# A change to a kernel

A Trainium2 kernel in raw Bass. Each change is traced through the code before it is run; then its result is given, and at the end why.

## The inputs

From the reference program:

~~~python
D_MODEL = 1024
BATCH = 1
SEQ = 512
DEPTH = 1
DEC_BATCH = 8
DEC_SEQ = 4
PAST_LEN = 4096
PAGE_SIZE = 128
CHUNK = 128
D_A = D_MODEL
H_A = 4
DH_A = D_A // H_A
D_RNN = D_MODEL
H_B = 8
BLK_B = D_RNN // H_B
CONV_W = 4
LRU_C = 8.0
N_GROUPS = 4
E_PER_GROUP = 8
N_EXPERTS = N_GROUPS * E_PER_GROUP
D_EXPERT = 256
TOP_K_INNER = 2
EPS = 1e-6
D_IN = 2 * D_A + D_RNN + 2 * D_MODEL
SPLITS = (D_A, 2 * D_A, 2 * D_A + D_RNN, 2 * D_A + D_RNN + D_MODEL)
kernel_name = 'hybrid_gmlp_rglru_hmoe_step'
_drawn_inputs = setup_inputs
def setup_inputs(seed: int = 0) -> dict:
    key = jax.random.key(seed)
    ks = jax.random.split(key, 32)
    f32 = jnp.float32
    nrm = lambda k, shape, scale: jax.random.normal(k, shape, f32) * scale
    a_c = jax.random.uniform(ks[10], (DEPTH, D_RNN), f32, 0.9, 0.999)
    a0 = a_c ** (1.0 / LRU_C)
    return {
        'x_prompt': nrm(ks[0], (BATCH, SEQ, D_MODEL), 1.0),
        'x_sample': nrm(ks[1], (DEC_BATCH, DEC_SEQ, D_MODEL), 1.0),
        'state_lru_h': nrm(ks[2], (DEPTH, DEC_BATCH, D_RNN), 0.5),
        'state_conv': nrm(ks[3], (DEPTH, DEC_BATCH, CONV_W - 1, D_RNN), 1.0),
        'norm1': 1.0 + nrm(ks[4], (DEPTH, D_MODEL), 0.05),
        'w_in': nrm(ks[5], (DEPTH, D_MODEL, D_IN), D_MODEL ** -0.5),
        'ln_g': 1.0 + nrm(ks[6], (DEPTH, D_A), 0.05),
        'ln_b': nrm(ks[7], (DEPTH, D_A), 0.05),
        'w_s': nrm(ks[8], (DEPTH, H_A, CHUNK, CHUNK), CHUNK ** -0.5),
        'b_s': 1.0 + nrm(ks[9], (DEPTH, H_A, CHUNK), 0.1),
        'conv_w': nrm(ks[11], (DEPTH, CONV_W, D_RNN), CONV_W ** -0.5),
        'conv_b': nrm(ks[12], (DEPTH, D_RNN), 0.02),
        'lru_lambda': jnp.log(a0) - jnp.log1p(-a0),
        'w_rg_a': nrm(ks[13], (DEPTH, H_B, BLK_B, BLK_B), BLK_B ** -0.5),
        'b_rg_a': nrm(ks[14], (DEPTH, H_B, BLK_B), 0.02),
        'w_rg_x': nrm(ks[15], (DEPTH, H_B, BLK_B, BLK_B), BLK_B ** -0.5),
        'b_rg_x': nrm(ks[16], (DEPTH, H_B, BLK_B), 0.02),
        'w_out': nrm(ks[17], (DEPTH, D_MODEL, D_MODEL), D_MODEL ** -0.5),
        'norm2': 1.0 + nrm(ks[18], (DEPTH, D_MODEL), 0.05),
        'w_route_group': nrm(ks[19], (DEPTH, D_MODEL, N_GROUPS), D_MODEL ** -0.5),
        'b_route_group': nrm(ks[20], (DEPTH, N_GROUPS), 0.01),
        'w_route_expert': nrm(ks[21], (DEPTH, D_MODEL, N_EXPERTS), D_MODEL ** -0.5),
        'b_route_expert': nrm(ks[22], (DEPTH, N_EXPERTS), 0.01),
        'w_gate': nrm(ks[23], (DEPTH, N_EXPERTS, D_MODEL, D_EXPERT), D_MODEL ** -0.5),
        'w_up': nrm(ks[24], (DEPTH, N_EXPERTS, D_MODEL, D_EXPERT), D_MODEL ** -0.5),
        'w_down': nrm(ks[25], (DEPTH, N_EXPERTS, D_EXPERT, D_MODEL), D_EXPERT ** -0.5),
        'norm_f': 1.0 + nrm(ks[26], (D_MODEL,), 0.05),
    }
def setup_inputs(seed=0):
    import zlib
    import numpy as np
    out = dict(_drawn_inputs(seed))
    spreads = {}
    factors = {'b_rg_a': 5.34, 'b_rg_x': 5.368, 'b_route_group': 8.0, 'b_route_expert': 3.867}
    for name, (base, spread) in spreads.items():
        noise = np.random.default_rng([zlib.crc32(name.encode()), seed]).standard_normal(out[name].shape)
        drawn = base * np.exp(spread * noise) if base else spread * noise
        out[name] = __import__('jax').numpy.asarray(drawn.astype(out[name].dtype))
    for name, factor in factors.items():
        out[name] = (out[name] * factor).astype(out[name].dtype)
    return out
~~~

## The kernel

This version passes the check below. Parts that the changes do not touch are left out, as marked.

~~~python
from contextlib import ExitStack
import concourse.bass as bass
from concourse import mybir
P = 128
D = 1024
KT = D // P
SEQ = 512
NT = SEQ // P
DB, DS = 8, 4
S = DB * DS
TA = SEQ + S
TILES = NT + 1
# ... lines 13 to 15 left out
NE = NG * EG
NL = NG + NE
FE = 256
CAP = 64
PAIRS = NE // 2
MAXCHUNK = -(-TA // CAP)
EXTRA = 2 * TA // CAP
HEAD = 12
TAIL = PAIRS - HEAD
XC_ = EXTRA + TAIL
# ... lines 26 to 37 left out
READ = (1, 0, 2, NT - 1)
# ... lines 39 to 43 left out
FIRST = 1
KEPT = HEAD - 1
GATED = 6
SWAP = range(7, PAIRS - 1)
N_EXTRA, N_ORDER = 1, 1 + EXTRA
N_NEED, N_COUNT, N_KEPT = N_ORDER + PAIRS, N_ORDER + PAIRS + 1, N_ORDER + PAIRS + 2
# ... lines 50 to 78 left out
def build(nc, x, wmix, wgate, chan, wst, bs, rows, wr, br, wmoe, y, vp, vs, st):
# ... lines 80 to 83 left out
    K = 1024
    BASE = -(-nc.sbuf_base // 64) * 64
    GU = KT * 512
    EW = GU + 2 * D
    wslot = [[at(f"wslot{q}{s}", (first + s * 24) * K, [P, EW]) for s in range(2)]
# ... lines 89 to 118 left out
    colh = at("colh", R_T + 2560, [P, 2, TILES, PAIRS], BF16)
    toks = at("toks", R_T + 2880, [P, 2, 2, TILES, 2, PAIRS], BF16)
    pick = at("pick", R_T + 4160, [P, 2, TILES, NE])
    rsk = at("rsk", R_T + 5440, [P, 3, 2, TILES, PAIRS], BF16)
# ... lines 123 to 127 left out
    R_E = R_W + 16 * K
    xg = at("xg", R_E, [P, D])
    xgT = at("xgT", R_E + 4 * K, [P, KT, P])
    yo = at("yo", R_E + 8 * K, [P, D])
    hs = at("hs", R_E + 12 * K, [P, FE])
    hm = at("hm", R_E + 13 * K, [P, FE])
    hT = at("hT", R_E + 14 * K, [P, 2, P])
# ... lines 135 to 145 left out
    ident = small("ident", [P, P])
    ones = small("ones", [P, P], F32)
# ... lines 148 to 215 left out
    rt = small("rt", [P, PAIRS])
    rtx = small("rtx", [P, XC_])
    idx = small("idx", [P, 2, PAIRS], U32)
# ... lines 219 to 222 left out
    warm = small("warm", [P, 1])
# ... lines 224 to 229 left out
    with ExitStack() as ctx:
        ps = ctx.enter_context(nc.psum_tensor("ps", [P, 8, 512], F32))
# ... lines 232 to 237 left out
        part_in = [[[sem(f"part{n}_in{q}{s}") for s in range(2)] for q in range(3)] for n in range(3)]
        ahead_in = sem("ahead_in")
        last_in = [sem("last_in0"), sem("last_in1")]
        last_gu_in = [sem("last_gu_in0"), sem("last_gu_in1")]
# ... lines 242 to 247 left out
        y_out = sem("y_out")
# ... lines 249 to 254 left out
        held = sem("held")
# ... lines 256 to 327 left out
        xgT_sb = sem("xgT_sb")
# ... lines 329 to 331 left out
        gu_mm = sem("gu_mm")
        silu_done = sem("silu_done")
        hm_ready = sem("hm_ready")
        hT_mm = sem("hT_mm")
        hT_sb = sem("hT_sb")
        pair_mm = sem("pair_mm")
        yo_sb = sem("yo_sb")
# ... lines 339 to 366 left out
        PARTS = ((0, GU // 2), (GU // 2, GU), (GU, EW))
        LAST_GU = ((GU // 2, 3 * GU // 4), (3 * GU // 4, GU))
        LAST_DOWN = ((GU, GU + D), (GU + D, EW))
# ... lines 370 to 372 left out
        PE_TILE, PE_BANK = NT - 1, 0
        LGB, TABB, TOTB, WARMB = (3, 3, 3, 3, 1), 0, 5, 2
        HT_BANK = (3, 2)
# ... lines 376 to 384 left out
        def _(sp_):
# ... lines 386 to 413 left out
            def expert_part(q, s, n, part):
                lo, hi = PARTS[part]
                e.dma_start(wslot[q][s][:, lo:hi], wmoe[n][:, lo:hi]).then_inc(part_in[part][q][s], 16)
            def next_units(j):
                for p in range(4):
                    e.wait_ge(lo_ready, j * 4 + (8 + p + 1))
                    e.sem_inc(held, 1)
                    e.wait_ge(sproj, j + 1)
                    e.sem_inc(held, 1)
                    e.dma_start(raw[:, p, :, :], wmix[bass.ds(j * 4 + (12 + p), 1)].rearrange("a p k c -> (a p) k c")).then_inc(raw_in[p], 16)
# ... lines 424 to 477 left out
            e.dma_start(at0[:], wmoe[0][:, GU // 2:GU].rearrange("p (n c) -> p n c", n=4)).then_inc(part_in[1][0][0], 16)
# ... lines 479 to 481 left out
            def refill_part(q, count, number, part):
                lo, hi = PARTS[part]
                e.wait_ge((gu_half, gu_mm, pair_mm)[part], count)
                e.sem_inc(held, 1)
                for s in range(2):
                    e.dma_start(wslot[q][s][:, lo:hi], wmoe[bass.ds(number + s, 1), :, lo:hi].rearrange(
                        "a p c -> (a p) c")).then_inc(part_in[part][q][s], 16)
# ... lines 489 to 491 left out
            for n in range(3):
                e.wait_ge(gu_first, n + 1)
                for s in range(2):
                    e.dma_start(wslot[0][s][:, n * 512:n * 512 + 512], wmoe[12 + s][:, n * 512:n * 512 + 512]).then_inc(first_in, 16)
            e.wait_ge(gu_half, 1)
            for s in range(2):
                e.dma_start(wslot[0][s][:, 1536:2048], wmoe[12 + s][:, 1536:2048]).then_inc(part_in[0][0][s], 16)
            e.wait_ge(gu_mm, 1)
            e.dma_start(wslot[0][1][:, GU // 2:GU], wmoe[7][:, GU // 2:GU]).then_inc(part_in[1][0][1], 16)
# ... lines 501 to 506 left out
            nx = e.value_load(nxi[0:1, 0:1], min_val=0, max_val=EXTRA)
# ... lines 508 to 511 left out
            def further(count, m):
                refill(2, count, e.value_load(nxi[0:1, bass.ds(m + N_EXTRA, 1)], min_val=0, max_val=NE - 2))
            need = e.value_load(nxi[0:1, N_NEED:N_NEED + 1], min_val=0, max_val=1)
            with e.If(need > 0):
                further(HEAD, 0)
            with e.If(nx > 1):
                with e.Fori(1, nx) as m:
                    further(m + HEAD, m)
            refill(2, nx + HEAD, order(14))
            def last_half(lo, hi, signals):
                for s in range(2):
                    e.dma_start(wslot[0][s][:, lo:hi], wmoe[NE - 2 + s][:, lo:hi]).then_inc(signals[s], 16)
            e.wait_ge(gu_half, nx + (HEAD + 1))
            e.sem_inc(held, 1)
            last_half(*PARTS[0], part_in[0][0])
            e.wait_ge(gu_mm, nx + (HEAD + 1))
            e.sem_inc(held, 1)
            last_half(*LAST_GU[0], part_in[1][0])
            last_half(*LAST_GU[1], last_gu_in)
            e.wait_ge(pair_mm, nx + (HEAD + 1))
            e.sem_inc(held, 1)
            last_half(*LAST_DOWN[0], part_in[2][0])
            last_half(*LAST_DOWN[1], last_in)
            e.wait_ge(pair_mm, nx + (PAIRS - 2))
            e.sem_inc(held, 1)
# ... lines 537 to 540 left out
            e.wait_ge(y_out, nx * 16 + 16 * PAIRS)
            e.sem_inc(held, 1)
# ... lines 543 to 553 left out
        def _(g):
            own = Steps(g, pool_s)
            g.memset(bdiag[:], 0.0).then_inc(masks, 1)
            own.then(g.memset(ident[:], 0.0))
            g.affine_select(out=ident[:], in_=ident[:], compare_op=ALU.not_equal, fill=1.0, base=0,
# ... lines 559 to 566 left out
            g.memset(ones[:], 1.0).then_inc(masks, 1)
# ... lines 568 to 584 left out
            with g.Fori(1, KT) as j:
                g.wait_ge(gates_mm, FIRST + j)
                g.dma_start(gw[:], wgate[bass.ds(j, 1)].rearrange("a p w c -> (a p) w c")).then_inc(gw_in, 16)
            g.wait_ge(unit_done, STEPS)
            def gather_at(offsets):
                g.indirect_dma_start(
                    out=xg[:, :], out_offset=None, in_=xnd,
                    in_offset=bass.IndirectOffsetOnAxis(ap=offsets, axis=0),
                    bounds_check=TA - 1, oob_is_err=False).then_inc(xg_in, 16)
            def gather(table, column, count):
                g.tensor_copy(colg[:], table[:, 0, column]).then_inc(colg_copied, 1)
                g.wait_ge(colg_copied, count)
                g.sem_inc(held, 1)
                gather_at(colg[:, 0:1])
            def scatter_at(offsets):
                g.indirect_dma_start(
                    out=ytok, out_offset=bass.IndirectOffsetOnAxis(ap=offsets, axis=0),
                    in_=yo[:, :], in_offset=None, bounds_check=2 * TA - 1, oob_is_err=False).then_inc(y_out, 16)
            def scatter(table, column, count):
                g.wait_ge(yo_sb, FIRST + count)
                g.sem_inc(held, 1)
                g.tensor_copy(coly[:], table[:, 1, column]).then_inc(coly_copied, 1)
                g.wait_ge(coly_copied, count)
                g.sem_inc(held, 1)
# ... lines 609 to 614 left out
            scatter_at(idx[:, 1, PAIRS - 1:PAIRS])
            g.wait_ge(xgT_mm, FIRST + 1)
            gather(idx, slice(1, 2), 1)
            def rows_of_passes(a, b):
                with g.Fori(a, b) as G:
                    g.wait_ge(xgT_mm, FIRST + G + 2)
                    g.sem_inc(held, 1)
                    gather(idx, bass.ds(G + 2, 1), G + 2)
                    scatter(idx, bass.ds(G, 1), G + 1)
            rows_of_passes(0, SWAP[0] - 2)
            g.wait_ge(swapped, 1)
            rows_of_passes(SWAP[0] - 2, HEAD - 2)
            g.wait_ge(extra_ready, 1)
            nx = g.value_load(nxi[0:1, 0:1], min_val=0, max_val=EXTRA)
            for n in (HEAD - 2, HEAD - 1):
                g.wait_ge(xgT_mm, FIRST + n + 2)
                gather(idxx, slice(n + 2 - HEAD, n + 3 - HEAD), n + 2)
                scatter(idx, slice(n, n + 1), n + 1)
            with g.Fori(0, nx + (TAIL - 2)) as m:
                g.wait_ge(xgT_mm, FIRST + m + (HEAD + 2))
                g.sem_inc(held, 1)
                gather(idxx, bass.ds(m + 2, 1), m + (HEAD + 2))
                scatter(idxx, bass.ds(m, 1), m + (HEAD + 1))
            g.wait_ge(yo_sb, FIRST + nx + (PAIRS - 1))
            g.sem_inc(held, 1)
            scatter_at(idx[:, 1, PAIRS - 2:PAIRS - 1])
        @block.scalar
        def _(a):
            own = Steps(a, act_s)
            for first_one in (sproj_sb, xr_ev, u_ev, ga_ev, gates_ev, yo_sb, hT_sb):
                a.sem_inc(first_one, FIRST)
            def split_hi(n, slot, hslot, count):
                a.wait_ge(raw_in[slot], count)
                a.activation(WH[hslot], raw[:, slot, :, :].rearrange("p k c -> p (k c)"),
                             ACT.Copy).then_inc(hi_ready, 1)
            def v_hi(n):
# ... lines 651 to 653 left out
                a.activation(VH[n % 4], raw[:, n % RAW, :, :].rearrange("p k c -> p (k c)"),
                             ACT.Copy).then_inc(hi_ready, 1)
            a.wait_ge(ss_ready, 1)
            own.then(a.activation(rstd[:], ss[:], ACT.Sqrt))
            def x_hi(t):
                for b in range(2):
                    a.wait_ge(xT_ready, 2 * t + b + 1)
                    a.activation(xh[:, 4 * b:4 * b + 4, t * P:(t + 1) * P],
                                 ps[:, TB[2 * t + b], :].rearrange("p (k c) -> p k c", k=4), ACT.Copy).then_inc(xh_ready, 1)
# ... lines 663 to 666 left out
            def x_root(t):
                r = rowsof(t)
                a.wait_ge(sq_ready, 2 * t + 1)
                a.activation(rstd[0:r, t:t + 1], ss[0:r, t:t + 1], ACT.Sqrt, scale=1.0 / D, bias=eps[0:r, :]).then_inc(sq_ready, 1)
# ... lines 671 to 689 left out
            a.activation(t8[:, 1, :], t8[:, 0, :], ACT.Exp, scale=-1.0).then_inc(ex_out, 1)
            def v_rows_out(half, tiles):
                c = slice(half * 512, half * 512 + 512)
# ... lines 693 to 698 left out
            a.activation(sp[:], ps[:, v_banks(0)[1], :], ACT.Copy).then_inc(vsum, 1)
# ... lines 700 to 707 left out
            a.activation(sp[:], ps[:, v_banks(1)[1], :], ACT.Copy).then_inc(vsum, 1)
# ... lines 709 to 713 left out
            with a.Fori(0, KT) as j:
# ... lines 715 to 719 left out
                a.activation(sp[:], ps[:, 6, :], ACT.Copy).then_inc(sproj_sb, 1)
# ... lines 721 to 723 left out
                a.activation(XR[:, 3:3 + SEQ], ps[:, 0, :], ACT.Copy).then_inc(xr_ev, 1)
                a.wait_ge(sproj_T, FIRST + j + 1)
                a.activation(sq[:].rearrange("p u s -> p (u s)"), ps[:, 7, 0:4 * S], ACT.Copy).then_inc(sq_sb, 1)
                a.wait_ge(sq_sb, j + 1)
                a.activation(XR[:, 3 + SEQ:XRW].rearrange("p (b s) -> p b s", b=DB)[:, :, 3:7],
                             sq[:, 0, :].rearrange("p (b s) -> p b s", b=DB), ACT.Copy).then_inc(xr_ev, 1)
# ... lines 730 to 732 left out
                a.activation(U[:, 0:SEQ], ps[:, 1, :], ACT.Copy).then_inc(u_ev, 1)
                a.activation(smp(U), sq[:, 1, :], ACT.Copy).then_inc(u_ev, 1)
# ... lines 735 to 739 left out
                a.activation(GA[:, 0:SEQ], ps[:, 2, :], ACT.Tanh, scale=0.5).then_inc(ga_ev, 1)
                a.activation(smp(GA), sq[:, 2, :], ACT.Tanh, scale=0.5).then_inc(ga_ev, 1)
                a.wait_ge(u_poly, j + 1)
                a.activation(U1[:], U1[:], ACT.Tanh, scale=GELU_K).then_inc(u_tanh, 1)
                a.wait_ge(gates_mm, FIRST + j + 1)
                for w, T in ((0, TR), (1, TI)):
                    b = hb[:, bass.ds(j, 1), w]
                    a.activation(T[:, 0:SEQ], ps[:, 4 + w, :], ACT.Tanh, scale=0.5, bias=b).then_inc(gates_ev, 1)
                    a.activation(smp(T), ps[:, 7, (4 + w) * S:(5 + w) * S], ACT.Tanh, scale=0.5, bias=b).then_inc(gates_ev, 1)
                cp, cn = csp[:, bass.ds(j, 1), 0], csp[:, bass.ds(j, 1), 1]
                a.wait_ge(gates_ev, FIRST + j * 4 + 4)
                a.activation(A[:], TR[:], ACT.Exp, scale=cp, bias=cp).then_inc(a_ready, 1)
                a.activation(TR[:], TR[:], ACT.Tanh, scale=cn, bias=cn).then_inc(a_ready, 1)
# ... lines 753 to 756 left out
                a.activation(ps[:, 3, :], ps[:, 3, :], ACT.Tanh, scale=0.5).then_inc(gb_ev, 1)
                a.activation(gbs[:], sq[:, 3, :], ACT.Tanh, scale=0.5).then_inc(gb_ev, 1)
# ... lines 759 to 767 left out
            def xT2_copy(count, k):
                a.wait_ge(xT2_mm, count)
                a.activation(xn2T[:, k:k + 2, :], ps[:, 6, :].rearrange("p (k c) -> p k c", k=2), ACT.Copy).then_inc(xT2_sb[0], 1)
            def by_tokens(count, bank, lo, hi):
                a.wait_ge(lgT_mm, count)
                a.activation(sp[:, lo:hi], ps[:, bank, lo:hi], ACT.Copy).then_inc(lgT_sb, 1)
            for m in range(2 * UNITS_O):
# ... lines 775 to 780 left out
                if m in (5, 8):
                    if m == 8:
                        a.wait_ge(vfold, 3)
                    a.activation(sp[:], ps[:, O_ROWS[m // 8], :], ACT.Copy).then_inc(vsum, 1)
# ... lines 785 to 809 left out
            a.activation(xn2T[:, 4:KT, 0:P], ps[:, 6, :].rearrange("p (k c) -> p k c", k=4), ACT.Copy).then_inc(xT2_sb[0], 1)
# ... lines 811 to 814 left out
            for cleared in (xg, yo):
                a.activation(cleared[:], x1[:, 0, :], ACT.Copy, scale=0.0).then_inc(zeroed, 1)
# ... lines 817 to 820 left out
            def expert_pass(G, scale):
                a.activation(warm[:], ones[:, 0:1], ACT.Silu)
                a.wait_ge(gu_mm, G + 1)
                a.activation(hs[:], ps[:, 2, 0:FE], ACT.Silu, scale=scale).then_inc(silu_done, 1)
                for f in range(2):
                    a.wait_ge(hT_mm, G * 2 + (f + 1))
                    a.activation(hT[:, f, :], ps[:, HT_BANK[f], 0:P], ACT.Copy).then_inc(hT_sb, 1)
                a.wait_ge(pair_mm, G + 1)
                a.wait_ge(y_out, G * 16 + 16)
                a.activation(yo[:], ps[:, 6:8, :].rearrange("p b c -> p (b c)"), ACT.Copy).then_inc(yo_sb, 1)
            a.wait_ge(rt_ready, 1)
            expert_pass(0, rt[:, 0:1])
            with a.Fori(1, SWAP[0]) as G:
                expert_pass(G, rt[:, bass.ds(G, 1)])
            a.wait_ge(swapped, 1)
            with a.Fori(SWAP[0], HEAD) as G:
                expert_pass(G, rt[:, bass.ds(G, 1)])
            a.wait_ge(nx_ready, 1)
            a.wait_ge(extra_ready, 2)
            nx = a.value_load(nxi[0:1, 0:1], min_val=0, max_val=EXTRA)
            with a.Fori(0, nx + (TAIL - 1)) as m:
                expert_pass(m + HEAD, rtx[:, bass.ds(m, 1)])
            a.wait_ge(gate_rows_mm, 2)
# ... lines 844 to 850 stand in the diff
                r = rowsof(t)
                if t == NT:
                    a.wait_ge(sample_mm, 1)
                    rows_ = ps[0:S, SAMPLE_BANK:SAMPLE_BANK + 2, :].rearrange("p b c -> p (b c)")
                elif t == PE_TILE:
                    a.wait_ge(tile_mm, 1)
                    rows_ = ps[:, PE_BANK:PE_BANK + 2, :].rearrange("p b c -> p (b c)")
                else:
                    a.wait_ge(added[t], 1)
                    rows_ = x1[:, t, :]
                a.wait_ge(n2_sq, 2 * TILES + n)
                a.activation(junk3[0:r, :], rows_, ACT.Square, accum_out=ss[0:r, t:t + 1]).then_inc(n2_sq, 1)
                a.wait_ge(n2_sq, 2 * TILES + n + 1)
                a.activation(rstd[0:r, t:t + 1], ss[0:r, t:t + 1], ACT.Sqrt, scale=1.0 / D, bias=eps[0:r, :]).then_inc(fin_sq, 1)
        @block.vector
        def _(d):
            own = Steps(d, dve_s)
            for first_one in (conv_done, ya_done, merged, xgT_sb, hm_ready):
                d.sem_inc(first_one, FIRST)
# ... lines 870 to 879 left out
            def x_lo(t):
                for b in range(2):
                    d.wait_ge(xh_ready, 2 * t + b + 1)
                    part = slice(4 * b, 4 * b + 4), slice(t * P, t * P + P)
# ... lines 884 to 927 left out
            def router_constants():
                d.wait_ge(masks, 8)
                own.then(d.tensor_tensor_scan(iota[:], ones[:], ones[:], 0.0, ALU.mult, ALU.add))
                own.then(d.tensor_scalar(iota[:], iota[:], -1.0, None, ALU.add))
                d.tensor_scalar(caps[:], iota[:, 1:MAXCHUNK], float(CAP), None, ALU.mult)
# ... lines 933 to 939 left out
                own.then(d.tensor_scalar(slots[:, CAP:P], slots[:, CAP:P], ODD - CAP, None, ALU.add))
# ... lines 941 to 946 left out
                d.tensor_tensor(halves2[:], ident[:, 0:NL], ident[:, CAP:CAP + NL], ALU.add)
                own.then(d.memset(mcnt[:], 0.0))
                d.tensor_copy(onesb[:], ones[:])
# ... lines 950 to 985 left out
            def convolution(j):
                col = lambda c, n=1: ch[:, bass.ds(j, 1), c:c + n].rearrange("p a c -> p (a c)")
# ... lines 988 to 1000 left out
                sj = so[:, bass.ds(j, 1), :].rearrange("p a c -> p (a c)")
                d.tensor_copy(sj[:, 9:12], XR[:, SEQ:SEQ + 3])
                d.tensor_copy(sj[:, 12:36].rearrange("p (b s) -> p b s", b=DB), xrs[:, :, 4:7]).then_inc(conv_done, 1)
            def channel(j, last):
                col = lambda c, n=1: ch[:, bass.ds(j, 1), c:c + n].rearrange("p a c -> p (a c)")
                sj = so[:, bass.ds(j, 1), :].rearrange("p a c -> p (a c)")
# ... lines 1007 to 1013 left out
                d.tensor_tensor(U1[:], U1[:], zT[:, bass.ds(j, 1), :].rearrange("p a t -> p (a t)"), ALU.mult).then_inc(u_free, 1)
# ... lines 1015 to 1041 left out
                mh, ml = [mhl[:, :, n, bass.ds(j, 1), :].rearrange("p g a t -> p g (a t)") for n in range(2)]
                rows_ = M[:, 0:SEQ].rearrange("p (g t) -> p g t", g=2)
                own.then(d.tensor_copy(mh, rows_))
                own.then(d.tensor_copy(ms[:, bass.ds(j, 1), :].rearrange("p a t -> p (a t)"), M[:, SEQ:TA]))
# ... lines 1046 to 1081 left out
            def add_rows(half, p, bank):
                t = TILE_AT[p]
                c = slice(half * 512, half * 512 + 512)
# ... lines 1085 to 1118 left out
            def route_count(a, b):
# ... lines 1120 to 1131 left out
                d.sem_inc(cnt_in, 1)
            def route_columns(a, b):
                pairs = ohe[:, :, a:b, :].rearrange("p s t (e h) -> p s t e h", h=2)
                own.then(d.tensor_tensor(colh[:, :, a:b, :], pairs[:, :, :, :, 0], pairs[:, :, :, :, 1], ALU.add))
                for part in range(2):
                    for y_ in range(2):
                        d.tensor_tensor(toks[:, part, :, a:b, y_, :], colh[:, :, a:b, :],
                                        bc2(tokc[:, part, y_, :, a:b], PAIRS), ALU.mult).then_inc(pos_ready, 1)
# ... lines 1140 to 1144 left out
            def rstd_columns(a, b):
                for part in range(3):
                    d.tensor_tensor(rsk[:, part, :, a:b, :], colh[:, :, a:b, :],
                                    rsp[:, part, a:b].rearrange("p (s t c) -> p s t c", s=1, c=1).broadcast_to([P, 2, b - a, PAIRS]),
# ... lines 1149 to 1236 left out
            d.tensor_scalar(idx[:].rearrange("p y c -> p (y c)"), ps[:, TABB, 0:2 * PAIRS], -1.0, NOWHERE,
# ... lines 1238 to 1241 left out
            d.tensor_copy(rt[:], ps[:, 4, 0:PAIRS]).then_inc(rt_ready, 1)
# ... lines 1243 to 1249 left out
            for s in range(2):
                d.tensor_scalar(dgs[:, s, :], ident[0:S, 0:S], gate[0:S, s, POS[NT]:POS[NT] + 1], None, ALU.mult).then_inc(dgs_ready, 1)
            nck = MAXCHUNK - 1
            def extra_counts():
                d.wait_ge(total_mm, 1)
                per = ps[:, TOTB, 0:NE].rearrange("p (e h) -> p e h", h=2)
                most, n, upto, above = xcnt[:, 0, 0:PAIRS], xcnt[:, 1, 0:PAIRS], xcnt[:, 0, PAIRS:NE], xcnt[:, 1, PAIRS:NE]
                one = lambda k: word[0:1, k:k + 1]
                word = c8[0:1, PAIRS:NE, :].rearrange("p e c -> p (e c)")
                own.then(d.reduce_max(most, per, axis=AX))
                own.then(d.tensor_tensor(c8[:, 0:PAIRS, :], bc(most, nck), row(caps[:], PAIRS), ALU.is_gt))
                own.then(d.reduce_sum(n, c8[:, 0:PAIRS, :], axis=AX))
                own.then(d.tensor_tensor_scan(upto, ones[:, 0:PAIRS], n, 0.0, ALU.mult, ALU.add))
# ... lines 1263 to 1265 left out
                own.then(d.tensor_tensor(key17[0:1, :, 0:PAIRS], xcnt[0:1, 0:1, 0:PAIRS].broadcast_to([1, EXTRA, PAIRS]),
                                         iota[0:1, 0:EXTRA].rearrange("p (m a) -> p m a", a=1).broadcast_to([1, EXTRA, PAIRS]), ALU.is_gt))
                own.then(d.reduce_sum(cnt17[0:1, :], key17[0:1, :, 0:PAIRS], axis=AX))
# ... lines 1269 to 1275 left out
                d.tensor_scalar(nxi[0:1, N_COUNT:N_COUNT + 1], one(1), -16.0, 16.0 * (HEAD // 3 + 1), ALU.mult, ALU.add)
# ... lines 1277 to 1281 left out
                moved, at_kept = word[0:1, 64:64 + PAIRS], word[0:1, 80:80 + PAIRS]
                d.tensor_scalar(moved, iota[0:1, 0:PAIRS], one(4), one(3), ALU.is_equal, ALU.mult)
                own.then(d.tensor_scalar(at_kept, iota[0:1, 0:PAIRS], float(KEPT), one(2), ALU.is_equal, ALU.mult))
                own.then(d.tensor_tensor(moved, moved, at_kept, ALU.add))
                own.then(d.tensor_tensor(moved, moved, iota[0:1, 0:PAIRS], ALU.add))
                d.tensor_scalar(nxi[0:1, N_ORDER:N_ORDER + PAIRS], moved, 2.0, None, ALU.mult).then_inc(nx_ready, 1)
            def extra_slots():
# ... lines 1289 to 1298 left out
                own.then(d.scalar_tensor_tensor(out=posx[:], in0=chk[:], scalar=-float(CAP), in1=rkf, op0=ALU.mult, op1=ALU.add))
# ... lines 1300 to 1313 left out
            def rows_bank(b):
                k = slice(b * 4, b * 4 + 4)
                return d.tensor_tensor(xgT[:, k, :], ps[:, b, :].rearrange("p (k c) -> p k c", c=P),
                                       ch[:, k, C_G2:C_G2 + 1].broadcast_to([P, 4, P]), ALU.mult)
            def rows_T(G):
                d.wait_ge(xgT_half, G + 1)
                rows_bank(0).then_inc(rows_half, 1)
                d.wait_ge(xgT_mm, FIRST + G + 1)
                rows_bank(1).then_inc(xgT_sb, 1)
            def swap_columns():
# ... lines 1324 to 1327 left out
                d.tensor_copy(idx[:, :, KEPT:KEPT + 1], idx[:, :, bass.ds(kept, 1)])
                own.then(d.tensor_copy(rt[:, KEPT:KEPT + 1], rt[:, bass.ds(kept, 1)]))
                d.tensor_copy(idx[:, :, bass.ds(kept, 1)], turn[:, 0:2].rearrange("p (y a) -> p y a", a=1))
                own.then(d.tensor_copy(rt[:, bass.ds(kept, 1)], turn[:, 2:3]))
                d.sem_inc(swapped, 1)
            def extra_columns():
                d.wait_ge(tabx_mm, 1)
                own.then(d.tensor_copy(rtx[:, 0:EXTRA], ps[:, 4, 2 * EXTRA:3 * EXTRA]))
# ... lines 1336 to 1338 left out
                nx = d.value_load(nxi[0:1, 0:1], min_val=0, max_val=EXTRA)
                d.tensor_copy(idxx[:, :, bass.ds(nx, TAIL)], idx[:, :, HEAD:PAIRS]).then_inc(extra_ready, 1)
                d.tensor_copy(rtx[:, bass.ds(nx, TAIL)], rt[:, HEAD:PAIRS]).then_inc(extra_ready, 1)
                d.wait_ge(extra_ready, 2)
                return nx
            def gated(G, scale):
                d.wait_ge(silu_done, G + 1)
                for f in range(2):
                    c = slice(f * P, f * P + P)
                    d.scalar_tensor_tensor(out=hm[:, c], in0=ps[:, 2, FE + f * P:FE + f * P + P], scalar=scale, in1=hs[:, c],
                                           op0=ALU.mult, op1=ALU.mult).then_inc(hm_ready, 1)
            rows_T(0)
            gated(0, rt[:, 0:1])
            rows_T(1)
            extra_counts()
            gated(1, rt[:, 1:2])
            rows_T(2)
            extra_slots()
            gated(2, rt[:, 2:3])
            rows_T(3)
            swap_columns()
            nx = extra_columns()
            def last_gates():
# ... lines 1362 to 1364 left out
                for s in range(2):
                    d.tensor_scalar(dgt[:, s, :], ident[:], gate[:, s, POS[PE_TILE]:POS[PE_TILE] + 1], None, ALU.mult)
                d.tensor_copy(stk[0:S, :], dgs[:, 0, :])
                d.tensor_copy(stk[2 * S:3 * S, :], ident[2 * S:3 * S, 2 * S:3 * S])
                own.then(d.tensor_copy(slot_at[:, 0:1], idx[:, 1, PAIRS - 1:PAIRS]))
                own.then(d.tensor_scalar(slot_at[:, 1:2], slot_at[:, 0:1], -float(TA), None, ALU.add))
                d.wait_ge(gate_rows_mm, 1)
                for s, out in ((0, wlast), (1, wtmp)):
                    d.scalar_tensor_tensor(out=out[:, 0:SEQ], in0=tok_at[:, 0:SEQ], scalar=slot_at[:, s:s + 1],
                                           in1=ps[:, 4 + s, :], op0=ALU.is_equal, op1=ALU.mult)
                    i = d.scalar_tensor_tensor(out=out[:, SEQ:TA], in0=tok_at[:, SEQ:TA], scalar=slot_at[:, s:s + 1],
                                               in1=ps[:, 3, (8 + s) * S:(9 + s) * S], op0=ALU.is_equal, op1=ALU.mult)
                own.then(i)
                d.tensor_tensor(wlast[:], wlast[:], wtmp[:], ALU.add).then_inc(wlast_ready, 1)
            with d.Fori(3, GATED) as G:
                gated(G, rt[:, bass.ds(G, 1)])
                rows_T(G + 1)
            last_gates()
            with d.Fori(GATED, HEAD) as G:
                gated(G, rt[:, bass.ds(G, 1)])
                rows_T(G + 1)
# ... lines 1386 to 1392 stand in the diff
                d.wait_ge(back_in[t][s], 16)
                return d.scalar_tensor_tensor(out=x1[:, t, :], in0=gy[:, s, t, :], scalar=gate[:, s, POS[t]:POS[t] + 1],
                                              in1=rows_, op0=ALU.mult, op1=ALU.add)
            def combine(t):
                own.then(slot(0, t, x1[:, t, :]))
                own.then(slot(1, t, x1[:, t, :]))
            def add_last(t, count):
                d.wait_ge(last_mm, count)
                d.tensor_tensor(x1[:, t, :], last_sums(t), x1[:, t, :], ALU.add).then_inc(added[t], 1)
            def final(t, rows_):
                r = rowsof(t)
                d.wait_ge(fin_sq, LENGTHS.index(t) + 1)
                own.then(d.reciprocal(rstd[0:r, t:t + 1], rstd[0:r, t:t + 1]))
                d.scalar_tensor_tensor(out=yf[0:r, t, :], in0=rows_, scalar=rstd[0:r, t:t + 1], in1=nf[0:r, :],
                                       op0=ALU.mult, op1=ALU.mult).then_inc(fin_ready, 1)
            d.wait_ge(const_in, NCONST)
            combine(1)
            d.wait_ge(last_mm, 1)
# ... lines 1411 to 1418 left out
            final(PE_TILE, ps[:, PE_BANK:PE_BANK + 2, :].rearrange("p b c -> p (b c)"))
            final(NT, ps[0:S, SAMPLE_BANK:SAMPLE_BANK + 2, :].rearrange("p b c -> p (b c)"))
        @block.tensor
        def _(pe):
            for first_one in (sproj_T, gates_mm, xgT_mm):
                pe.sem_inc(first_one, FIRST)
# ... lines 1425 to 1431 left out
            def sample_rows(slots_, u, sbank, sts):
                for q in range(4):
                    k = 2 * u - 2 + q
                    from_ = raw[:, slots_[q // 2], :, :].rearrange("p k c -> p (k c)")
                    i = pe.matmul(ps[S * q:S * q + S, sbank, :], sts[:, k, :], from_[:, q % 2 * 512:q % 2 * 512 + 512],
                                  start=k < 4, stop=k >= 4, tile_position=(0, S * q), skip_group_check=True)
                i.then_inc(rows_mm, 1)
            def v_tile(half, u, t):
                n = half * 4 + u
                for kk in range(2):
                    k = 2 * u + kk
                    c = slice(kk * 512, kk * 512 + 512)
                    tok = slice(t * P, t * P + P)
# ... lines 1445 to 1450 left out
            def xT(t):
                pe.wait_ge(xn_ready, t + 1)
                if t == NT:
                    for k in range(KT):
                        i = pe.transpose(ps[:, 3, k * S:(k + 1) * S], xt[0:S, NT, k * P:(k + 1) * P], ident[0:S, 0:S])
                    i.then_inc(xT_ready, 1)
                    return
                for b in range(2):
                    if 2 * t + b >= 3:
                        pe.wait_ge(xl_ready, 2 * t + b - 2)
                    for k in range(4):
                        i = pe.transpose(ps[:, TB[2 * t + b], k * P:(k + 1) * P],
                                         xt[:, t, (4 * b + k) * P:(4 * b + k + 1) * P], ident[:])
# ... lines 1464 to 1470 left out
            keep_warm(4, WARMB, ident)
            xT(0)
            keep_warm(2, WARMB, ident)
# ... lines 1474 to 1501 left out
            pe.matmul(ps[:, 7, :], ones[:], wsT[:].rearrange("p h t -> p (h t)"), start=True, stop=True).then_inc(rs_mm, 1)
# ... lines 1503 to 1545 left out
            def channel_tile(j, z_here):
# ... lines 1547 to 1551 left out
                for k in range(KT):
                    q = k % 4
                    i = pe.matmul(ps[S * q:S * q + S, 6, :].rearrange("p (u c) -> p u c", u=4), xs[:, k, :], raw[:, :, k, :],
                                  start=k < 4, stop=k >= 4, tile_position=(0, S * q), skip_group_check=True)
# ... lines 1556 to 1559 left out
                for p, freed in enumerate((xr_ev, u_ev, ga_ev, None)):
# ... lines 1561 to 1568 left out
                    for k in range(KT):
                        c = slice(k * P, k * P + P)
# ... lines 1571 to 1593 left out
            def o_unit(n, group, half, u, before):
# ... lines 1595 to 1600 left out
                for i, t in enumerate(((0, 1), (2, 3))[group]):
                    tok = slice(i * P, i * P + P)
                    for kk in range(2):
                        k = 2 * u + kk
                        c = slice(kk * 512, kk * 512 + 512)
# ... lines 1606 to 1624 left out
            def x1T(bank, where):
                for i, (t, k) in enumerate(where):
                    l = pe.transpose(ps[:, bank, i * P:(i + 1) * P], x1[:, t, k * P:(k + 1) * P], ident[:])
                l.then_inc(xT2_mm, 1)
            def logits_T(bank, rows_, lo, hi, ks):
                for k in ks:
                    h = CAP * (k % 2)
                    l = pe.matmul(ps[h:h + NL, bank, lo:hi], wrt[:, k, :], rows_[:, k, :], start=k < 2, stop=k >= KT - 2,
                                  tile_position=(0, h), skip_group_check=True)
                return l
            def logits(p, lo):
                return pe.matmul(lg_at(p), sp[:, lo:lo + rowsof(TILE_AT[p])], halves2[:], start=True, stop=True, skip_group_check=True)
            def rank_terms(bank, a, b, moving, stationary, start, stop):
                return pe.matmul(ps[:, bank, a * NE:b * NE], stationary[:], moving, start=start, stop=stop, skip_group_check=True)
# ... lines 1639 to 1649 left out
            for m in range(UNITS_O, 2 * UNITS_O):
# ... lines 1651 to 1658 left out
                if m == 9:
                    pe.wait_ge(x1_ready, 6)
                    for k in range(KT):
                        l = pe.transpose(ps[:, 4, k * S:(k + 1) * S], x1[0:S, NT, k * P:(k + 1) * P], ident[0:S, 0:S])
# ... lines 1663 to 1697 left out
            keep_warm(5, TOTB, ones)
# ... lines 1699 to 1701 left out
            def table(a, b, s, start, stop):
                for p in range(a, b):
                    r = rowsof(TILE_AT[p])
                    for part in range(2):
                        l = pe.matmul(ps[:, TABB, 0:2 * PAIRS], posh[0:r, s, p, :],
                                      toks[0:r, part, s, p].rearrange("p y c -> p (y c)"),
                                      start=start and p == a and part == 0, stop=stop and p == b - 1 and part == 1,
                                      skip_group_check=True)
# ... lines 1710 to 1714 left out
            keep_warm(1, TOTB, ones)
# ... lines 1716 to 1719 left out
            keep_warm(1, TOTB, ones)
            pe.wait_ge(rsk_ready, 6)
            for s in range(2):
                for p in range(TILES):
                    r = rowsof(TILE_AT[p])
                    for part in range(3):
                        l = pe.matmul(ps[:, 4, 0:PAIRS], posh[0:r, s, p, :], rsk[0:r, part, s, p, :],
# ... lines 1727 to 1731 left out
            keep_warm(2, WARMB, ones)
# ... lines 1733 to 1746 left out
            def transposes(G):
                pe.wait_ge(xg_in, G * 16 + 16)
                pe.wait_ge(xgT_sb, FIRST + G)
                for c in range(KT):
                    l = pe.transpose(ps[:, c // 4, (c % 4) * P:(c % 4 + 1) * P], xg[:, c * P:(c + 1) * P], ident[:])
# ... lines 1752 to 1754 left out
            def tile_half(h, stationary, rows_, start, stop):
                return pe.matmul(ps[:, PE_BANK + h, :], stationary, rows_, start=start, stop=stop, skip_group_check=True)
            def tile_terms(stationary, rows_, stop):
                for h in range(2):
                    l = tile_half(h, stationary, rows_[:, h * 512:h * 512 + 512], False, stop)
                return l
            def sample_terms(stationary, rows_, start, stop):
                for h in range(2):
                    l = pe.matmul(ps[0:S, SAMPLE_BANK + h, :], stationary, rows_[:, h * 512:h * 512 + 512], start=start, stop=stop)
                return l
            def last_terms(t, stationary, rows_, start, stop):
                for h in range(2):
                    l = pe.matmul(ps[:, LAST_BANK[t] + h, :], stationary, rows_[:, h * 512:h * 512 + 512], start=start, stop=stop,
                                  skip_group_check=True)
                return l
            def begin(bank):
                for h in range(2):
                    l = pe.matmul(ps[:, bank + h, :], onesb[:], row(onesb[:], 4), start=True, stop=False, skip_group_check=True)
                l.then_inc(gate_rows_mm, 1)
            def pair(G, q, weights_in, next_rows, half_in=None, first_at=None, first_pass=False):
                halves = range(len(weights_in))
# ... lines 1776 to 1784 stand in the diff
                    if c == 0 and first_at:
                        pe.wait_ge(ahead_in, 48)
# ... lines 1787 to 1795 stand in the diff
                                      at0[:, c - 4, :] if first_pass and c >= 4 and s == 0 else wslot[q][s][:, c * 512:(c + 1) * 512],
                                      start=c == 0, stop=c == KT - 1,
                                      tile_position=(0, CAP * s), skip_group_check=True)
                    if c < 3 and first_pass:
                        l.then_inc(gu_first, 1)
                    if c == 3:
                        l.then_inc(gu_half, 1)
                l.then_inc(gu_mm, 1)
                if next_rows:
                    transposes(G + 1)
                pe.wait_ge(hT_sb, FIRST + G * 2)
                for f in range(2):
                    pe.wait_ge(hm_ready, FIRST + G * 2 + (f + 1))
                    pe.transpose(ps[:, HT_BANK[f], 0:P], hm[:, f * P:(f + 1) * P], ident[:]).then_inc(hT_mm, 1)
                pe.wait_ge(hT_sb, FIRST + G * 2 + 1)
                for s in halves:
                    pe.wait_ge(part_in[2][q][s], weights_in[s])
                pe.wait_ge(yo_sb, FIRST + G)
# ... lines 1814 to 1822 stand in the diff
                            l = pe.matmul(ps[CAP * s:CAP * s + CAP, 6 + h, :], hT[:, f, CAP * s:CAP * s + CAP],
                                          wslot[q][s][:, o:o + 512], start=f == 0, stop=f == 1,
                                          tile_position=(0, CAP * s), skip_group_check=True)
                l.then_inc(pair_mm, 1)
            transposes(0)
            pair(0, 0, (16, 16), True, first_pass=True)
            pair(1, 1, (16, 16), True)
            pair(2, 2, (16, 16), True)
            extra_table()
            pair(3, 0, (32, 32), True, first_at=AHEAD)
            pair(4, 1, (32, 32), True)
            pair(5, 2, (32, 32), True)
            pe.wait_ge(dgs_ready, 2)
            pe.wait_ge(extra_ready, 2)
            for s in range(2):
                for t in range(NT):
                    pe.transpose(ps[:, 4 + s, t * P:(t + 1) * P], gate[:, s, POS[t]:POS[t] + 1].broadcast_to([P, P]), ident[:])
                l = pe.transpose(ps[:, 3, (8 + s) * S:(9 + s) * S], gate[0:S, s, POS[NT]:POS[NT] + 1].broadcast_to([S, P]), ident[0:S, 0:S])
            l.then_inc(gate_rows_mm, 1)
            pe.wait_ge(first_in, 96)
            with pe.Fori(2, HEAD // 3) as i:
                for q in range(3):
                    pair(i * 3 + q, q, (i * 16 + 16,) * 2, True, (i * 16,) * 2 if q == 0 else None)
            pe.wait_ge(wlast_ready, 1)
            begin(LAST_BANK[0])
            pe.wait_ge(nx_ready, 1)
            nx = pe.value_load(nxi[0:1, 0:1], min_val=0, max_val=EXTRA)
            use = 16 * (HEAD // 3 + 1)
            kept_in = pe.value_load(nxi[0:1, N_COUNT:N_COUNT + 1], min_val=use - 16, max_val=use)
            with pe.If(nx > 0):
                with pe.Fori(0, nx) as m:
# ... lines 1854 to 1861 stand in the diff
            pe.wait_ge(yo_sb, FIRST + nx + PAIRS)
            last_rows(0)
            last_rows(1)
            tile_terms(wlast[:, PE_TILE * P:(PE_TILE + 1) * P], yo, False)
            last_rows(2)
            pe.wait_ge(added[1], 1)
            sample_terms(wlast[:, SEQ:TA], yo[:], True, False)
            pe.wait_ge(back_in[PE_TILE][0], 16)
            tile_terms(dgt[:, 0, :], gy[:, 0, PE_TILE, :], False)
            pe.wait_ge(back_in[PE_TILE][1], 16)
            tile_terms(dgt[:, 1, :], gy[:, 1, PE_TILE, :], True).then_inc(tile_mm, 1)
            pe.wait_ge(stk_in, 16)
            pe.wait_ge(sample_in, 48)
            sample_terms(stk[:], gy[0:3 * S, 0, NT, :], False, True).then_inc(sample_mm, 1)
_INS = ["x", "wmix", "wgate", "chan", "wst", "bs", "rows", "wr", "br", "wmoe"]
_OUTS = [("y", (TA, D)), ("vp", (P, D)), ("vs", (S, D)), ("st", (P, KT, OUTC))]
def lay_out(np, i):
    f = lambda n: np.asarray(i[n])
# ... lines 1880 to 1923 left out
~~~

## The check

Each version is built for the chip and then run in the instruction-level simulator with its race detector on. The run must end, and the outputs must be finite and agree with the reference within bounds. A version can fail by a data race, a semaphore race, a deadlock, NaN or inf, wrong values, a read of memory that it has not written, or a refusal by the build. The simulator fills memory that was never written with NaN and refuses most reads of bytes that still belong to an earlier tile.

## Change 1, to the kernel above

~~~diff
--- before.py
+++ after.py
@@ -844,7 +844,17 @@
             a.activation(ps[:, LAST_BANK[0]:LAST_BANK[0] + 2, :].rearrange("p b c -> p (b c)"), x1[:, 0, :], ACT.Copy).then_inc(own_rows, 1)
             a.wait_ge(gate_rows_mm, 3)
             a.activation(ps[:, PE_BANK:PE_BANK + 2, :].rearrange("p b c -> p (b c)"), x1[:, PE_TILE, :], ACT.Copy).then_inc(own_rows, 1)
-            expert_pass(nx + (PAIRS - 1), rtx[:, bass.ds(nx + (TAIL - 1), 1)])
+            a.activation(warm[:], ones[:, 0:1], ACT.Silu)
+            for f in range(2):
+                c = slice(f * P, f * P + P)
+                a.wait_ge(gu_mm, nx + (PAIRS + f))
+                a.activation(hs[:, c], ps[:, 2, c], ACT.Silu, scale=rtx[:, bass.ds(nx + (TAIL - 1), 1)]).then_inc(silu_done, 1)
+            for f in range(2):
+                a.wait_ge(hT_mm, nx * 2 + (PAIRS * 2 - 1 + f))
+                a.activation(hT[:, f, :], ps[:, HT_BANK[f], 0:P], ACT.Copy).then_inc(hT_sb, 1)
+            a.wait_ge(pair_mm, nx + PAIRS)
+            a.wait_ge(y_out, nx * 16 + 16 * PAIRS)
+            a.activation(yo[:], ps[:, 6:8, :].rearrange("p b c -> p (b c)"), ACT.Copy).then_inc(yo_sb, 1)
             a.activation(warm[:], ones[:, 0:1], ACT.Sqrt)
             a.dma_start(st, so[:]).then_inc(done_out, 16)
             for n, t in enumerate(LENGTHS):
@@ -1386,7 +1396,11 @@
             with d.Fori(0, nx + (TAIL - 1)) as m:
                 gated(m + HEAD, rtx[:, bass.ds(m, 1)])
                 rows_T(m + (HEAD + 1))
-            gated(nx + (PAIRS - 1), rtx[:, bass.ds(nx + (TAIL - 1), 1)])
+            for f in range(2):
+                c = slice(f * P, f * P + P)
+                d.wait_ge(silu_done, nx + (PAIRS + f))
+                d.scalar_tensor_tensor(out=hm[:, c], in0=ps[:, 2, FE + f * P:FE + f * P + P], scalar=rtx[:, bass.ds(nx + (TAIL - 1), 1)],
+                                       in1=hs[:, c], op0=ALU.mult, op1=ALU.mult).then_inc(hm_ready, 1)
             def last_sums(t):
                 return ps[:, LAST_BANK[t]:LAST_BANK[t] + 2, :].rearrange("p b c -> p (b c)")
             def slot(s, t, rows_):
@@ -1776,9 +1790,6 @@
                 half_in = half_in or weights_in
                 pe.wait_ge(rows_half, G + 1)
                 pe.wait_ge(hm_ready, FIRST + G * 2)
-                if not next_rows:
-                    pe.wait_ge(xgT_sb, FIRST + G + 1)
-                    begin(PE_BANK)
                 for c in range(KT):
                     if c == 4:
                         pe.wait_ge(xgT_sb, FIRST + G + 1)
@@ -1787,9 +1798,6 @@
                     elif c % 4 == 0:
                         for s in halves:
                             pe.wait_ge(part_in[c // 4][q][s], 32 if first_pass and c and s == 0 else (weights_in if c else half_in)[s])
-                    if c == 6 and not next_rows:
-                        for s in halves:
-                            pe.wait_ge(last_gu_in[s], 16)
                     for s in halves:
                         l = pe.matmul(ps[CAP * s:CAP * s + CAP, 2, :], xgT[:, c, CAP * s:CAP * s + CAP],
                                       first_at[s * 4 + c] if first_at and c < 4 else
@@ -1814,9 +1822,6 @@
                 for f in range(2):
                     if f == 1:
                         pe.wait_ge(hT_sb, FIRST + G * 2 + 2)
-                    if f == 1 and not next_rows:
-                        for s in halves:
-                            pe.wait_ge(last_in[s], 16)
                     for h in range(2):
                         for s in halves:
                             o = GU + f * D + h * 512
@@ -1854,8 +1859,53 @@
                     pair(m + HEAD, 2, (m * 16 + kept_in,) * 2, True)
             pair(nx + HEAD, 0, (use, use), True, (use - 16, use - 16))
             pair(nx + (HEAD + 1), 1, (use, use), True)
+            def last_pair(G):
+                def hidden_T(f):
+                    pe.wait_ge(hm_ready, FIRST + G * 2 + (f + 1))
+                    pe.transpose(ps[:, HT_BANK[f], 0:P], hm[:, f * P:(f + 1) * P], ident[:]).then_inc(hT_mm, 1)
+                def down(f, h):
+                    for s in range(2):
+                        o = GU + f * D + h * 512
+                        l = pe.matmul(ps[CAP * s:CAP * s + CAP, 6 + h, :], hT[:, f, CAP * s:CAP * s + CAP],
+                                      wslot[0][s][:, o:o + 512], start=f == 0, stop=f == 1,
+                                      tile_position=(0, CAP * s), skip_group_check=True)
+                    return l
+                pe.wait_ge(hm_ready, FIRST + G * 2)
+                pe.wait_ge(xgT_sb, FIRST + G + 1)
+                pe.wait_ge(hT_sb, FIRST + G * 2)
+                begin(PE_BANK)
+                for f in range(2):
+                    for c in range(KT):
+                        for s in range(2):
+                            if f == 0 and c == 0:
+                                pe.wait_ge(part_in[0][0][s], use)
+                            if f == 0 and c == 4:
+                                pe.wait_ge(part_in[1][0][s], use + 16)
+                            if f == 0 and c == 6:
+                                pe.wait_ge(last_gu_in[s], 16)
+                        if f == 1 and c == 6:
+                            hidden_T(0)
+                        for s in range(2):
+                            o = c * 512
+                            l = pe.matmul(ps[CAP * s:CAP * s + CAP, 2, :].rearrange("p (w c) -> p w c", w=2)[:, :, f * P:f * P + P],
+                                          xgT[:, c, CAP * s:CAP * s + CAP],
+                                          wslot[0][s][:, o:o + 512].rearrange("p (w c) -> p w c", w=2)[:, :, f * P:f * P + P],
+                                          start=c == 0, stop=c == KT - 1, tile_position=(0, CAP * s), skip_group_check=True)
+                    l.then_inc(gu_mm, 1)
+                pe.wait_ge(hT_sb, FIRST + G * 2 + 1)
+                for s in range(2):
+                    pe.wait_ge(part_in[2][0][s], use + 16)
+                pe.wait_ge(yo_sb, FIRST + G)
+                down(0, 0)
+                hidden_T(1)
+                down(0, 1)
+                pe.wait_ge(hT_sb, FIRST + G * 2 + 2)
+                for s in range(2):
+                    pe.wait_ge(last_in[s], 16)
+                down(1, 0)
+                down(1, 1).then_inc(pair_mm, 1)
             pair(nx + (HEAD + 2), 2, (nx * 16 + kept_in,) * 2, True)
-            pair(nx + (HEAD + 3), 0, (use + 16, use + 16), False, (use, use))
+            last_pair(nx + (HEAD + 3))
             def last_rows(t):
                 last_terms(t, wlast[:, t * P:(t + 1) * P], yo, t != 0, True).then_inc(last_mm, 1)
             pe.wait_ge(own_rows, 2)
~~~

### Trace

**1. The diff, hunk by hunk.**
- Scalar: the last `expert_pass` becomes two half activations. Touches `hs`, bank 2, `hT`, `yo`, and semaphores `gu_mm`, `silu_done`, `hT_mm`, `hT_sb`, `pair_mm`, `y_out`, `yo_sb`.
- Vector: the last `gated` becomes two halves, each with its own `silu_done` wait. Touches bank 2, `hs`, `hm`, `hm_ready`.
- Tensor, `pair`: three `not next_rows` blocks go. These are `begin(PE_BANK)` with its `xgT_sb` wait, the `last_gu_in` wait and the `last_in` wait.
- Tensor: new `last_pair(G)` replaces the last `pair`. Gate/up runs in two column halves in bank 2, `hidden_T` uses banks 3 and 2, and `down` uses banks 6 and 7.

**2. Constants.** NE = 32, PAIRS = 16, HEAD = 12, TAIL = 4. The last pass is G = nx + 15. With nx = 0, G = 15 and `use` = 16·5 = 80.

**3. Do the removed waits reappear?** `begin(PE_BANK)` now follows `pe.wait_ge(xgT_sb, FIRST + G + 1)`. `last_gu_in` is waited at f = 0, c = 6, and `last_in` before `down(1, 0)`. `part_in[0]` is awaited at 80, `part_in[1]` and `part_in[2]` at 96. The old call passed `(use + 16, ...)` with half `(use, use)`, so the thresholds are the same. Part 1 at 96 covers columns up to 3·GU/4, which is c = 4 and 5; `last_gu_in` covers c = 6 and 7. `rows_half` is no longer awaited, but vector issues `rows_bank(0)`, then a wait, then `rows_bank(1).then_inc(xgT_sb, 1)` on one FIFO engine, and the later signal stands behind the earlier op. `gu_half` is not incremented in the last pair; its printed waits reach only `nx + (HEAD + 1)` = 13, which earlier pairs supply.

**4. Counts for nx = 0.** Before the last pass, `gu_mm` = 15, `silu_done` = 15, `hm_ready` = 1 + 30, `hT_mm` = 30 and `hT_sb` = 1 + 30.
- f = 0: PE raises `gu_mm` to 16; ACT waits `nx + (PAIRS + f)` = 16, then `silu_done` = 16; DVE waits 16, then `hm_ready` = 32. `hidden_T(0)` waits 1 + 30 + 1 = 32.
- f = 1: `gu_mm` 17, `silu_done` 17, `hm_ready` 33; `hidden_T(1)` waits 33.
- ACT waits `hT_mm` 31 and 32, from `PAIRS * 2 - 1 + f`. PE waits `hT_sb` 32 and 33.
- `pair_mm` 16, `y_out` 256 and `yo_sb` FIRST + 15 agree with the old pass formula.

**5. Is there a cycle?** ACT performs both silus before its first `hT` copy. PE needs `hm_ready` 32 at f = 1, c = 6, which requires only silu 0 and the first DVE half. PE then finishes c = 6 and 7, raises `gu_mm` to 17, and ACT continues. `hidden_T(1)` precedes the second `hT_sb` wait, and DVE's second half needs only silu 1. Every wait has a supplier earlier in its chain, so no deadlock.

**6. Does the second `start` destroy the first half?** At f = 1, c = 0 the flag clears the written bits over all of bank 2 on the quadrants written. The Trainium skill's PSUM page states that only bits are cleared, never data. The f = 0 group has already had its c = 7 matmul, and nothing accumulates into its columns again. The f = 1 columns 128:256 and 384:512 are overwritten at c = 0 and added to afterwards. The output `[64, 2, 128]` and the moving slice `[128, 2, 128]` have matching shapes with 256 columns, inside one bank. Values hold as far as arithmetic goes.

**7. Bank 2 between f = 0 and f = 1: who reads while PE writes?** After f = 0, c = 7, `l.then_inc(gu_mm, 1)` raises 16. PE next issues f = 1, c = 0. The only waits in that loop are guarded by `f == 0`, except `if f == 1 and c == 6: hidden_T(0)`. So c = 0 to 5, twelve matmuls, write `ps[..., 2, ...]` with no wait on ACT or DVE.

On `gu_mm` = 16, ACT executes `a.activation(hs[:, c], ps[:, 2, c], ACT.Silu, ...)` on columns 0:128 of the same bank, all 128 partitions. The two streams start from the same event and nothing orders them. The bytes are disjoint, because PE is on 128:256 and 384:512, but bank and quadrants are the same.

The PSUM page of the Trainium skill says a TensorE write and a ScalarE read on one bank × quadrant at once raise `PSUM_COLLISION`, disjoint columns included, and that the reader mostly gets wrong data. Its rule is to guard by bank, not by address.

**8. Does the vector half have the same exposure?** After `silu_done` = 16, DVE reads `ps[:, 2, 256:384]`. PE's c = 0 to 5 may still be writing bank 2; nothing waits for them. The c = 6 matmuls do come after `hm_ready` 32, so c = 6 and 7 are ordered after both first-half reads. Only c = 0 to 5 lack an order.

**9. Did the old layout avoid this?** In `pair`, all gate/up matmuls end before `gu_mm`, one ACT read covers 0:256, and DVE starts only after `silu_done`. The f = 1 transpose into bank 2 waits for the second `hm_ready`. `HT_BANK = (3, 2)` keeps the f = 0 transpose out of bank 2 while DVE still reads it, and keeps the f = 1 transpose out of bank 3 while ACT copies `hT`. Each access was ordered by bank, so step 7 is a new situation.

**10. Remaining places.** `hidden_T(0)` writes bank 3 after `hT_sb` ≥ FIRST + 30, so the previous copy is done. `hidden_T(1)` writes bank 2 after both DVE halves. `down(0, 0)` follows `yo_sb` ≥ FIRST + 15, so banks 6 and 7 have been copied out. ACT's f = 1 silu (columns 128:256) follows `gu_mm` 17, after all gate/up matmuls. It could meet DVE's first read of bank 2 only if that were still running, but `gu_mm` 17 sits behind `hidden_T(0)` and hence behind `hm_ready` 32. Writes to `hs` halves and `hm` halves are disjoint; earlier readers are ordered through `hm_ready` and `hT_mm`.

**11. Weighing.** Counts, thresholds and arithmetic close. One fault stays open: PE writes bank 2 for f = 1, c = 0 to 5 while ACT, then DVE, read the f = 0 columns of that bank, and no semaphore orders them. It arises on essentially every schedule, because PE continues immediately after the signal that releases ACT. The forecast is a PSUM bank conflict reported as a race. The residual doubt is whether the detector orders by bank or only by bytes; with bytes alone the version would pass.

Verdict before the run: it fails with a data race (chance of passing: 24 in 100).

### Result

The version failed with a data race.

~~~text
PsumBankConflict: PSUM bank conflict (core 0): Activation READ(ps) and the earlier PE WRITE(ps) both use PSUM bank 2, partitions 0-31, and nothing orders them: the earlier instruction is PE instruction #2188 and engine Activation is only synchronized with PE instructions through #2177.
Prior Instruction I-5002 :  PE Matmult out=[dt.float32@ps_set+1152:[[4096, 64], [256, 2], [1, 128]]] in=[dt.float32@wslot00_49_set+2688:[[6144, 128], [256, 2], [1, 128]], dt.float32@xgT_94_set+640:[[1024, 128], [1, 64]]] start_tensor_calc=False stop_tensor_calc=False tile_size=(128, 64) tile_position=(0, 0) 
Current Instruction I-1718 : ACT Activation out=[dt.float32@hs_96_set:[[256, 128], [1, 128]]] in=[dt.float32@ps_set+1024:[[4096, 128], [1, 128]], 0, dt.float32@rtx_172_set:R[Activation_tmp_1716][[21, 128], [1, 1]], 0] func=ActivationFunctionType.Silu  update:S[silu_done]++1
~~~

## Trying a fix

Step 7 found this. PE #2188 is `f == 1`, c = 5, s = 0 (wslot offset 2688 = 5·512 + 128). ACT's first half silu is ordered only through #2177, the last `f == 0` matmul. Step 8's DVE read is equally exposed, so each half needs its own bank.

~~~diff
--- before.py
+++ after.py
@@ -849,8 +849,8 @@
                 c = slice(f * P, f * P + P)
                 a.wait_ge(gu_mm, nx + (PAIRS + f))
-                a.activation(hs[:, c], ps[:, 2, c], ACT.Silu, scale=rtx[:, bass.ds(nx + (TAIL - 1), 1)]).then_inc(silu_done, 1)
+                a.activation(hs[:, c], ps[:, 2 + f, c], ACT.Silu, scale=rtx[:, bass.ds(nx + (TAIL - 1), 1)]).then_inc(silu_done, 1)
             for f in range(2):
                 a.wait_ge(hT_mm, nx * 2 + (PAIRS * 2 - 1 + f))
-                a.activation(hT[:, f, :], ps[:, HT_BANK[f], 0:P], ACT.Copy).then_inc(hT_sb, 1)
+                a.activation(hT[:, f, :], ps[:, 2 + f, 0:P], ACT.Copy).then_inc(hT_sb, 1)
             a.wait_ge(pair_mm, nx + PAIRS)
             a.wait_ge(y_out, nx * 16 + 16 * PAIRS)
@@ -1400,5 +1400,5 @@
                 c = slice(f * P, f * P + P)
                 d.wait_ge(silu_done, nx + (PAIRS + f))
-                d.scalar_tensor_tensor(out=hm[:, c], in0=ps[:, 2, FE + f * P:FE + f * P + P], scalar=rtx[:, bass.ds(nx + (TAIL - 1), 1)],
+                d.scalar_tensor_tensor(out=hm[:, c], in0=ps[:, 2 + f, FE + f * P:FE + f * P + P], scalar=rtx[:, bass.ds(nx + (TAIL - 1), 1)],
                                        in1=hs[:, c], op0=ALU.mult, op1=ALU.mult).then_inc(hm_ready, 1)
             def last_sums(t):
@@ -1863,5 +1863,5 @@
                 def hidden_T(f):
                     pe.wait_ge(hm_ready, FIRST + G * 2 + (f + 1))
-                    pe.transpose(ps[:, HT_BANK[f], 0:P], hm[:, f * P:(f + 1) * P], ident[:]).then_inc(hT_mm, 1)
+                    pe.transpose(ps[:, 2 + f, 0:P], hm[:, f * P:(f + 1) * P], ident[:]).then_inc(hT_mm, 1)
                 def down(f, h):
                     for s in range(2):
@@ -1888,5 +1888,5 @@
                         for s in range(2):
                             o = c * 512
-                            l = pe.matmul(ps[CAP * s:CAP * s + CAP, 2, :].rearrange("p (w c) -> p w c", w=2)[:, :, f * P:f * P + P],
+                            l = pe.matmul(ps[CAP * s:CAP * s + CAP, 2 + f, :].rearrange("p (w c) -> p w c", w=2)[:, :, f * P:f * P + P],
                                           xgT[:, c, CAP * s:CAP * s + CAP],
                                           wslot[0][s][:, o:o + 512].rearrange("p (w c) -> p w c", w=2)[:, :, f * P:f * P + P],
~~~

The `f == 1` matmuls now write bank 3 while ACT and DVE read bank 2. Bank 3 is free after `hT_sb` ≥ FIRST + G * 2. `hidden_T(0)` moves to bank 2 and `hidden_T(1)` to bank 3, each behind the `hm_ready` that ends that bank's reads, so no open accumulation is cleared. No count changes. The remaining risk is a second fault hidden by the first, perhaps in left-out bank assignments; it weighs little. Chance of passing: 88 in 100.

The patched version passed the check.

The run confirms that with each half in its own bank no race, deadlock or wrong value is left in the simulator; the patched version was not run on a chip. The patch cures the fault and keeps the overlap and the whole change. "so each half needs its own bank" is too strong: a wait before the `f == 1` matmuls would also order the accesses, at the cost of that overlap. No hunk was tested alone.

## Why change 1 failed

The deciding rule is in the message and in the Trainium skill's PSUM page: two engines on one bank × quadrant need an order even at disjoint columns. On a chip such an overlap raises `PSUM_COLLISION` and the reader mostly gets wrong data (not run). Before the change, `gu_mm` rose only after all gate/up matmuls of a pass, and PE's next write to bank 2 waited for `hm_ready`, so the reads had the bank to themselves.

The trace in hindsight. The forecast was right, and step 7 decided it; the message names one of its twelve matmuls. The result settles step 11's doubt: the checker compares bank and partitions, not only bytes. Step 8's exposure, the DVE read, is not named by the message; the patched version does not have it, since PE's `f == 1` matmuls write another bank. The pass also fits steps 3 to 5, whose waits and counts the patched version keeps. It does not test step 6's second `start` in one bank, since the halves no longer share one.

To carry over. When a PSUM result is split into column halves so that an engine can read one while TensorE computes the other, check that the halves lie in different banks, or that a wait separates the read from the next matmuls; disjoint columns in one bank do not suffice.
